# A change to a kernel

A Trainium2 kernel in raw Bass. Each change is traced through the code before it is run; then its result is given, and at the end why.

## The inputs

From the reference program:

~~~python
D_MODEL = 1024
BATCH = 1
SEQ = 1024
DEPTH = 2
N_EVEN = (DEPTH + 1) // 2
N_ODD = DEPTH // 2
NORM_EPS = 1e-5
GLA_HEADS = 4
GLA_DK = 64
GLA_DV = 128
GLA_KEY = GLA_HEADS * GLA_DK
GLA_VAL = GLA_HEADS * GLA_DV
GLA_GATE_RANK = 16
GLA_GATE_NORMALIZER = 16.0
GLA_CHUNK = 64
RWKV_HEADS = 8
RWKV_HEAD = 64
RWKV_W = RWKV_HEADS * RWKV_HEAD
RWKV_DECAY_RANK = 64
RWKV_A_RANK = 64
RWKV_LN_EPS = 64e-5
RWKV_SHIFT = 3 * RWKV_W + RWKV_DECAY_RANK + RWKV_A_RANK
MIX0 = GLA_VAL + RWKV_W
SPLIT0 = [GLA_KEY, 2 * GLA_KEY, 2 * GLA_KEY + GLA_VAL,
          2 * GLA_KEY + GLA_VAL + GLA_GATE_RANK,
          2 * GLA_KEY + GLA_VAL + GLA_GATE_RANK + RWKV_SHIFT]
IN0 = 2 * GLA_KEY + GLA_VAL + GLA_GATE_RANK + RWKV_SHIFT + MIX0
SPLIT_RWKV = [RWKV_W, 2 * RWKV_W, 3 * RWKV_W, 3 * RWKV_W + RWKV_DECAY_RANK]
SWA_Q_HEADS = 16
SWA_KV_HEADS = 4
SWA_GROUP = SWA_Q_HEADS // SWA_KV_HEADS
SWA_HEAD = 64
WINDOW = 128
ROPE_DIMS = SWA_HEAD // 4
ROPE_THETA = 500000.0
def setup_inputs(seed: int = 0) -> dict:
    key = jax.random.key(seed)
    ks = jax.random.split(key, 24)
    f32 = jnp.float32
    nrm = lambda k, s: jax.random.normal(k, s, f32)
    return {
        "x": nrm(ks[0], (BATCH, SEQ, D_MODEL)),
        "norm_w": 1.0 + 0.02 * nrm(ks[1], (DEPTH, D_MODEL)),
        "w_in0": nrm(ks[2], (N_EVEN, D_MODEL, IN0)) * D_MODEL ** -0.5,
        "gla_gk_up": nrm(ks[3], (N_EVEN, GLA_GATE_RANK, GLA_KEY)) * GLA_GATE_RANK ** -0.5,
        "gla_gk_bias": 0.1 * nrm(ks[4], (N_EVEN, GLA_KEY)),
        "gla_norm_w": 1.0 + 0.02 * nrm(ks[5], (N_EVEN, GLA_DV)),
        "rwkv_mu": jax.random.uniform(ks[6], (N_EVEN, RWKV_SHIFT), f32),
        "rwkv_w0": jax.random.uniform(ks[7], (N_EVEN, RWKV_W), f32, -4.0, 1.0),
        "rwkv_w_up": nrm(ks[8], (N_EVEN, RWKV_DECAY_RANK, RWKV_W)) * 0.5 * RWKV_DECAY_RANK ** -0.5,
        "rwkv_a0": 0.2 * nrm(ks[9], (N_EVEN, RWKV_W)),
        "rwkv_a_up": nrm(ks[10], (N_EVEN, RWKV_A_RANK, RWKV_W)) * 0.5 * RWKV_A_RANK ** -0.5,
        "rwkv_k_k": 0.85 + 0.05 * nrm(ks[11], (N_EVEN, RWKV_W)),
        "rwkv_k_a": 1.0 + 0.05 * nrm(ks[12], (N_EVEN, RWKV_W)),
        "rwkv_r_k": 0.1 * nrm(ks[13], (N_EVEN, RWKV_HEADS, RWKV_HEAD)),
        "rwkv_ln_w": 1.0 + 0.02 * nrm(ks[14], (N_EVEN, RWKV_W)),
        "rwkv_ln_b": 0.02 * nrm(ks[15], (N_EVEN, RWKV_W)),
        "w_out0": nrm(ks[16], (N_EVEN, MIX0, D_MODEL)) * MIX0 ** -0.5,
        "w_in1": nrm(ks[17], (N_ODD, D_MODEL, IN1)) * D_MODEL ** -0.5,
        "b_in1": 0.02 * nrm(ks[18], (N_ODD, SWA_QKV)),
        "attn_sinks": 0.5 * nrm(ks[19], (N_ODD, SWA_Q_HEADS)),
        "w_out1": nrm(ks[20], (N_ODD, MIX1, D_MODEL)) * MIX1 ** -0.5,
        "b_out1": 0.02 * nrm(ks[21], (N_ODD, D_MODEL)),
        "final_norm_w": 1.0 + 0.02 * nrm(ks[22], (D_MODEL,)),
    }
def setup_inputs(seed=0):
    import zlib
    import numpy as np
    out = dict(_drawn_inputs(seed))
    spreads = {}
    factors = {'gla_gk_bias': 3.512,
     'gla_norm_w': 101.02,
     'rwkv_w_up': 3.812,
     'rwkv_k_k': 71.96,
     'rwkv_k_a': 2.891,
     'rwkv_ln_w': 128.466,
     'rwkv_ln_b': 118.995,
     'b_in1': 106.64,
     'attn_sinks': 200.0,
     'b_out1': 47.891,
     'final_norm_w': 22.606,
     'rwkv_r_k': 8.0,
     'w_in1': 4.582,
     'w_out1': 4.341}
    for name, (base, spread) in spreads.items():
        noise = np.random.default_rng([zlib.crc32(name.encode()), seed]).standard_normal(out[name].shape)
        drawn = base * np.exp(spread * noise) if base else spread * noise
        out[name] = __import__('jax').numpy.asarray(drawn.astype(out[name].dtype))
    for name, factor in factors.items():
        out[name] = (out[name] * factor).astype(out[name].dtype)
    return out
~~~

## The kernel

This version passes the check below. Parts that the changes do not touch are left out, as marked.

~~~python
from contextlib import ExitStack
import concourse.bass as bass
from concourse import mybir
F = mybir.dt.float32
I32 = mybir.dt.int32
ALU = mybir.AluOpType
ACT = mybir.ActivationFunctionType
AX = mybir.AxisListType
ds = bass.ds
P = 128
T = 1024
D = 1024
KT = D // P
TT = T // P
C = 64
NC = T // C
HB = 512
PAIRS = 4
GP = 2
LEVELS = 6
EPS = 1e-5
# ... lines 22 to 25 left out
Q_TILES = 8
NEG = -1.0e30
# ... lines 28 to 34 left out
NPAR = _at
# ... lines 36 to 42 left out
def trunk(nc, x, w0t, wup, gkup, wout0, w1t, wv1, bv1, wout1, par, bout1, fnorm, ident_d, istack_d, bdones_d,
          maska_d, scan_d, maskd_d, maskb_d, cos_d, sin_d, band_d, out):
    root = ExitStack()
    with root:
        def sb(name, shape, dt=F, ctx=root):
            return ctx.enter_context(nc.sbuf_tensor(name, shape, dt))
        def sem(name):
            return root.enter_context(nc.semaphore(name))
        PS = [root.enter_context(nc.psum_tensor(f"ps{i}", [P, HB], F)) for i in range(8)]
        par_sb = sb("par", [P, NPAR])
        ident = sb("ident", [P, P])
        istack = sb("istack", [P, C])
        small = sb("small", [P, 64])
        def col(name, i=0, n=1):
            return par_sb[:, _COLS[name] + i:_COLS[name] + i + n]
        const_in = sem("const_in")
        const2_in = sem("const2_in")
        row_in = [sem(f"row_in{t}") for t in range(TT)]
        turns = [0]
        norms, norm_sems = [0], {}
# ... lines 63 to 70 stand in the diff
                norm_sems.update((n, sem("norm_" + n)) for n in
                                 "squared rooted inverted scaled turned kept_act kept_dve eps_set".split())
            squared, rooted, inverted, scaled, turned, kept_act, kept_dve, eps_set = norm_sems.values()
            r, g0 = TT * again, 2 * TT * again
            ms, sd, rs, eps = small[:, 0:8], small[:, 8:16], small[:, 16:24], small[:, 24:25]
# ... lines 76 to 82 stand in the diff
                        extra_load(sp)
# ... lines 84 to 92 stand in the diff
                        act.wait_ge(squared, r + t + 1)
                        act.activation(sd[:, t:t + 1], ms[:, t:t + 1], ACT.Sqrt, bias=eps, scale=1.0 / D).then_inc(rooted, 1)
                    act.wait_ge(const_in, 16 * 3)
                    for g in range(1, 16, 2):
                        half, k = divmod(g, KT)
                        act.wait_ge(turned, g0 + g + 1)
                        act.activation(dst[:, k, half * HB:(half + 1) * HB], PS[g % 4][:], ACT.Copy,
                                       scale=col(norm_name, k)).then_inc(kept_act, 1)
# ... lines 101 to 107 stand in the diff
                        dve.tensor_scalar(normed[:, t, :], rows[:, t, :], rs[:, t:t + 1], None, ALU.mult).then_inc(scaled, 1)
                        if t == 3:
                            dve.wait_ge(const_in, 16 * 3)
                    for g in range(0, 16, 2):
                        half, k = divmod(g, KT)
                        dve.wait_ge(turned, g0 + g + 1)
                        dve.tensor_scalar(dst[:, k, half * HB:(half + 1) * HB], PS[g % 4][:], col(norm_name, k), None,
                                          ALU.mult).then_inc(kept_dve, 1)
                @block.tensor
                def _(pe):
# ... lines 118 to 124 stand in the diff
                        for j in range(4):
# ... lines 126 to 225 stand in the diff
    nrm, cum, e2, e1a = (GV[:, i, :] for i in range(4))
    nka, mid = small[:, 32:36], small[:, 40:56]
    tile_bank = [PS[0:2], PS[2:4]]
    tile_done = sem("tile_done")
    tile_kept = sem("tile_kept")
    mixed = sem("mixed")
    xw_tanh = sem("xw_tanh")
    low_done = sem("low_done")
# ... lines 234 to 242 left out
    chain = sem("p0_chain")
# ... lines 244 to 252 left out
    with nc.Block() as block:
        @block.sync
        def _(sp):
            with sp.Fori(1, W0_TILES // 2) as i:
                for n in range(2):
                    sp.wait_ge(tile_done, 2 * i + (n - 1))
                    sp.sem_inc(step, 1)
                    sp.dma_start(WB[:, n], w0t[ds(2 * i + n, 1)].rearrange("o p k c -> (o p) k c")).then_inc(w_in[n], 16)
        @block.tensor
        def _(pe):
            def tile(n, par, turn=None):
                pe.wait_ge(w_in[par], 16 * (n // 2 if turn is None else turn) + 16)
                if not isinstance(n, int) or n >= 2:
                    pe.wait_ge(tile_kept, n - 1)
                for h in range(2):
                    for k in range(KT):
                        last = pe.matmul(tile_bank[par][h][:], WB[:, par, k, :], HN[:, k, h * HB:(h + 1) * HB],
                                         start=(k == 0), stop=(k == KT - 1))
                last.then_inc(tile_done, 1)
            tile(0, 0)
            tile(1, 1)
            pe.wait_ge(const_in, 16 * 4)
# ... lines 275 to 375 left out
            def link(ins):
                count[0] += 1
                ins.then_inc(chain, 1)
                dve.wait_ge(chain, count[0])
# ... lines 380 to 440 left out
def chunks0(nc, sb, sem, ctx, PS, AR, BK, VT, QK, GV, G, GG, small, ident, istack, maska_d, maskd_d, maskb_d):
    def buf(name, shape, dt=F):
        return sb(name, shape, dt, ctx=ctx)
# ... lines 444 to 462 left out
    GQS, GKS = (buf(n, [P, GP, 2, C]) for n in ("GQS", "GKS"))
    GVS = buf("GVS", [P, GP, 2, C])
    GA = buf("GA", [P, GP, 2, C])
    GVT, GS, GO = (buf(n, [P, GP, P]) for n in ("GVT", "GS", "GO"))
# ... lines 467 to 474 left out
    def after(eng, name, n, plain=False):
# ... lines 476 to 481 left out
    with nc.Block() as block:
        @block.sync
        def _(sp):
            sp.dma_start(maska[:], maska_d).then_inc(s["masks_in"], 16)
            sp.dma_start(maskd[:], maskd_d).then_inc(s["masks_in"], 16)
            sp.dma_start(maskb[:], maskb_d).then_inc(s["masks_in"], 16)
# ... lines 488 to 614 left out
        def _(dve):
# ... lines 616 to 632 left out
            def normalise(n):
# ... lines 634 to 640 left out
                for h, rows in halves():
                    ins = dve.tensor_tensor(OB[rows, :, h, :], OC[rows], lsd[rows].unsqueeze(2).to_broadcast([C, PAIRS, C]),
                                            ALU.mult)
                ins.then_inc(s["ob_kept"], 1)
            def body(c, apply=True):
                b = PS[0][:].rearrange("p (q a t) -> p q a t", q=PAIRS, a=2)
                def mask_to(dst, src, kind, done):
                    for h, rows in halves():
                        ins = dve.tensor_tensor(dst[rows, kind, :, h, :], src[rows, :, kind],
# ... lines 650 to 721 left out
        def _(act):
# ... lines 723 to 742 left out
            def body(c, apply=True, last=False):
                if apply:
                    keep_u(c)
                for l in range(1, LEVELS):
# ... lines 747 to 764 left out
                    if l == 4:
# ... lines 766 to 774 left out
                        act.activation(grs, gss, ACT.Sqrt, scale=1.0 / P, bias=geps).then_inc(s["g_rooted"], 1)
                after(act, "g_ot", c + 1)
                keep(GV[:, :, ds(c * C, C)], PS[7][:, 0:GP * P].rearrange("p (q t) -> p q t", t=C), "g_out_kept")
            act.wait_ge(s["joints_set"], 1)
            act.wait_ge(s["staged_zero"], 1)
            stage_a(0)
            body(0, apply=False)
            with act.Fori(1, NC - 1) as c:
                body(c)
            body(NC - 1, last=True)
            keep_u(NC)
            root(NC)
# ... lines 787 to 910 stand in the diff
    chain = sem("p1_chain")
    step = sem("p1_step")
    bqs = small[:, 32:40]
    swap = [8 + i for i in range(8)] + list(range(8)) + list(range(16, 32))
# ... lines 915 to 922 stand in the diff
                    sp.sem_inc(step, 1)
                    sp.dma_start(W1[:, n], w1t[ds(2 * i + n, 1)].rearrange("o p k c -> (o p) k c")).then_inc(w_in[n], 16)
        @block.tensor
        def _(pe):
            pe.wait_ge(rope_in, 64)
            for t in range(TT):
                if t >= 2:
                    pe.wait_ge(v_kept, t - 1)
                for k in range(KT):
                    last = pe.matmul(PS[4 + t % 2][:, 0:256], HN[:, k, t * P:(t + 1) * P], WV[:, k, :],
                                     start=(k == 0), stop=(k == KT - 1))
                last.then_inc(v_done, 1)
            def tile(n, par, turn):
                pe.wait_ge(w_in[par], 16 * turn + 16)
                if not isinstance(n, int):
                    pe.wait_ge(tile_kept, n - 1)
                for h in range(2):
                    for k in range(KT):
                        last = pe.matmul(PS[2 * par + h][:], W1[:, par, k, :], HN[:, k, h * HB:(h + 1) * HB],
                                         start=(k == 0), stop=(k == KT - 1))
                last.then_inc(tile_done, 1)
# ... lines 944 to 949 left out
        def _(act):
            def keep(n, dst, func, **kw):
                act.wait_ge(tile_done, n + 1)
                for h in range(2):
                    ins = act.activation(dst[:, h * HB:(h + 1) * HB], PS[2 * (n % 2) + h][:], func, **kw)
                ins.then_inc(tile_kept, 1)
            act.wait_ge(bq, 1)
            for j in range(Q_TILES):
                keep(W1_Q + j, QT[:, j, :], ACT.Identity, scale=GLA_SCALE, bias=bqs[:, j:j + 1])
            for j in range(2):
                keep(W1_K + j, KTT[:, j, P:], ACT.Identity, bias=col("b_k", j))
            for j in range(KT):
                keep(W1_GATE + j, SG1[:, j, :], ACT.Silu)
        @block.vector
        def _(dve):
            count = [0]
            def link(ins):
                count[0] += 1
                ins.then_inc(chain, 1)
                dve.wait_ge(chain, count[0])
            dve.tensor_scalar(bqs, col("b_q", 0, 8), GLA_SCALE, None, ALU.mult).then_inc(bq, 1)
            dve.memset(KTT[:, :, 0:P], 0.0)
            dve.memset(V1[:, 0, :], 0.0)
            dve.wait_ge(rope_in, 64)
            for t in range(TT):
                dve.wait_ge(v_done, t + 1)
                dve.tensor_tensor(V1[:, t + 1, :], PS[4 + t % 2][:, 0:256], BV[:], ALU.add).then_inc(v_kept, 1)
            for j in range(Q_TILES + 2):
                x = QT[:, j, :] if j < Q_TILES else KTT[:, j - Q_TILES, P:]
                dve.wait_ge(tile_kept, j + 1)
                link(dve.stream_shuffle(SW[:], x, swap))
# ... lines 981 to 1000 stand in the diff
    STEPS = Q_TILES * NB
    with nc.Block() as block:
        def after(eng, name, n, plain=False):
            if not isinstance(n, int) or n > 0:
                eng.wait_ge(s[name], n)
                if plain:
                    eng.sem_inc(s["step"], 1)
        def there(i, count):
            return not isinstance(i, int) or 0 <= i < count
        def over_blocks(eng, body, drain=True):
            for n in range(2):
                body(n, n, 0, range(Q_TILES))
            with eng.Fori(1, NB // 2) as i:
                for n in range(2):
                    body(2 * i + n, n, i, range(Q_TILES))
            if drain:
# ... lines 1017 to 1028 stand in the diff
                after(pe, "scored", g - 1)
                for a in range(2):
                    rows = slice(a * C, (a + 1) * C)
                    last = pe.matmul(PS[2 * (j % 2) + a][:, 0:2 * P], QS[rows, u, j, :], KS2[rows, u, j // 4, :],
                                     start=True, stop=True)
                last.then_inc(s["s_prod"], 1)
            def turn_probs(t, j):
                after(pe, "exped", t + 1)
                after(pe, "pt_kept", t - 1)
                for a in range(2):
                    for b in range(2):
                        last = pe.transpose(PS[4 + j % 2][:, (2 * a + b) * P:(2 * a + b + 1) * P],
                                            PR[:, j % 2, a, b * P:(b + 1) * P], ident[:])
                last.then_inc(s["turned"], 1)
            def values(t, j, n, half):
# ... lines 1044 to 1046 left out
                for a in range(2):
                    kv = 2 * (j // 4) + a
                    for b in range(2):
                        last = pe.matmul(PS[6 + j // HT][:, (j % HT) * P + a * C:(j % HT) * P + (a + 1) * C],
# ... lines 1051 to 1053 left out
                last.then_inc(s["pv_done"], 1)
            def turn_output(half, b):
                after(pe, "o_kept", half + 1)
                for j in range(HT):
                    last = pe.transpose(PS[6 + b][:, j * P:(j + 1) * P], OS[:, HT * b + j, :], ident[:])
                last.then_inc(s["o_turned"], 1)
# ... lines 1060 to 1075 left out
        def _(act):
            def body(n, u, turn, steps):
                for j in steps:
                    g = Q_TILES * n + j
                    if not there(g, STEPS):
                        continue
                    after(act, "scored", g + 1)
                    after(act, "turned", g - 1)
                    for a in range(2):
                        h = 2 * j + a
                        ins = act.activation(PR[:, j % 2, a, :], SC[:, j % 2, a, :], ACT.Exp, scale=-1.0, bias=nm[:, h:h + 1],
                                             accum_out=rs[:, h:h + 1])
                    ins.then_inc(s["exped"], 1)
                    if j % HT == HT - 1:
                        half, hs = 2 * n + j // HT, slice(2 * (j + 1 - HT), 2 * (j + 1))
                        after(act, "es_in", half + 1)
                        act.activation(es[:, hs], es[:, hs], ACT.Exp).then_inc(s["es_exp"], 1)
            over_blocks(act, body)
        @block.vector
        def _(dve):
            def heads(b):
                return slice(2 * HT * b, 2 * HT * (b + 1))
            def mask_and_max(g, j, first):
# ... lines 1099 to 1105 left out
                ins.then_inc(s["scored"], 1)
            def sink_logits(half, b):
                after(dve, "scored", HT * (half + 1))
                dve.tensor_tensor(es[:, heads(b)], nm[:, heads(b)], nsink[:, heads(b)], ALU.subtract
                                  ).then_inc(s["es_in"], 1)
            def keep_probs(t, j):
                after(dve, "turned", t + 1)
                after(dve, "pv_done", t - 1)
                dve.tensor_copy(PT[:, j % 2].rearrange("p a k -> p (a k)"), PS[4 + j % 2][:]).then_inc(s["pt_kept"], 1)
            def denominators(half, b):
                after(dve, "es_exp", half + 1)
                dve.tensor_tensor(es[:, heads(b)], es[:, heads(b)], rs[:, heads(b)], ALU.add).then_inc(s["es_added"], 1)
                dve.wait_ge(s["es_added"], half + 1)
                dve.reciprocal(es[:, heads(b)], es[:, heads(b)]).then_inc(s["es_ready"], 1)
            def divide(half, b):
                after(dve, "es_ready", half + 1)
                after(dve, "pv_done", HT * (half + 1))
                dve.tensor_tensor(OS[:, HT * b:HT * (b + 1), :].rearrange("p j (a v) -> p (j a) v", a=2),
                                  PS[6 + b][:].rearrange("p (h v) -> p h v", v=C),
                                  es[:, heads(b)].unsqueeze(2).to_broadcast([P, 2 * HT, C]), ALU.mult
                                  ).then_inc(s["o_kept"], 1)
            def gate(half, b, n):
                after(dve, "o_turned", half + 1)
                sg = SG1[:, HT * b:HT * (b + 1), ds(n * P, P)]
                dve.tensor_tensor(sg, sg, PS[6 + b][:].rearrange("p (j q) -> p j q", j=HT), ALU.mult
                                  ).then_inc(s["gated"], 1)
            def body(n, u, turn, steps):
                for j in steps:
                    g, half = Q_TILES * n + j, 2 * n + j // HT
# ... lines 1135 to 1137 left out
                            sink_logits(half, j // HT)
                    if there(g - 2, STEPS):
                        keep_probs(g - 2, (j - 2) % Q_TILES)
                    if j % HT == 1 and there(half - 1, 2 * NB):
                        denominators(half - 1, 1 - j // HT)
                    if j % HT == HT - 1 and there(half - 1, 2 * NB):
                        divide(half - 1, 1 - j // HT)
                    if j % HT == 1 and there(half - 2, 2 * NB):
# ... lines 1146 to 1152 stand in the diff
    f = {k: np.ascontiguousarray(v) for k, v in inputs.items()}
    def tiles(w, cols):
        out = np.zeros((len(cols), P, KT, P), np.float32)
        for i, c in enumerate(cols):
            out[i, :, :, :len(c)] = w[:, c].reshape(KT, P, len(c)).transpose(1, 0, 2)
        return out
    def run(a, n=P):
        return list(range(a, a + n))
# ... lines 1161 to 1165 left out
    w0t = tiles(f["w_in0"][0], cols)
# ... lines 1167 to 1173 left out
    w1t = tiles(w1, [order[i * P:(i + 1) * P] for i in range(8)] + [run(kq + i * P) for i in range(2)]
                + [[gq1 + o for o in order[i * P:(i + 1) * P]] for i in range(8)])
    wv1 = np.ascontiguousarray(w1[:, vq:vq + 256].reshape(KT, P, 256).transpose(1, 0, 2))
    wout0 = np.ascontiguousarray(f["w_out0"][0].reshape(KT, P, D).transpose(1, 0, 2))
    wout1 = np.ascontiguousarray(f["w_out1"][0][order].reshape(KT, P, D).transpose(1, 0, 2))
    wup = np.zeros((P, 2, PAIRS * P), np.float32)
    wup[:C, 0], wup[C:, 1] = f["rwkv_w_up"][0], f["rwkv_a_up"][0]
    wup = wup.reshape(P, 2 * PAIRS * P)
    b_in = f["b_in1"][0]
# ... lines 1183 to 1189 left out
    par = np.zeros((P, NPAR), np.float32)
# ... lines 1191 to 1196 left out
    ident = np.eye(P, dtype=np.float32)
    istack = (t[:, None] == np.arange(C)).astype(np.float32)
    bdones = (h[:, None] == h[None, :]).astype(np.float32)
    cc = np.arange(C)
    maska = np.stack([t[:, None] < cc, t[:, None] <= cc], 1).astype(np.float32)
    scanm = np.broadcast_to((np.arange(T) % C != 0).astype(np.float32), (P, T)).copy()
# ... lines 1203 to 1222 left out
    band = np.stack([np.where(inside & (j >= P), 0.0, NEG), np.where(inside, 0.0, NEG)], 1).astype(np.float32)
# ... lines 1224 to 1243 left out
~~~

## The check

Each version is built for the chip and then run in the instruction-level simulator with its race detector on. The run must end, and the outputs must be finite and agree with the reference within bounds. A version can fail by a data race, a semaphore race, a deadlock, NaN or inf, wrong values, a read of memory that it has not written, or a refusal by the build. The simulator fills memory that was never written with NaN and refuses most reads of bytes that still belong to an earlier tile.

## Change 1, to the kernel above

~~~diff
--- before.py
+++ after.py
@@ -63,8 +63,8 @@
         def row_turn():
             turns[0] += 1
             return turns[0]
-        def norm_transpose(rows, normed, scratch, dst, norm_name, load=None, extra_load=None, next_loads=None):
-            turn = row_turn()
+        def norm_transpose(rows, normed, scratch, dst, norm_name, load=None, extra_load=None):
+            turn = row_turn() if load is not None else 0
             again = norms[0]
             norms[0] += 1
             if not again:
@@ -76,7 +76,7 @@
             with nc.Block() as block:
                 @block.sync
                 def _(sp):
-                    if load is not None:
+                    if rows is not None:
                         for t in range(TT):
                             sp.dma_start(rows[:, t, :], load[:, t, :]).then_inc(row_in[t], 16)
                     if extra_load:
@@ -84,9 +84,8 @@
                 @block.scalar
                 def _(act):
                     act.wait_ge(eps_set, again + 1)
-                    for t in range(TT):
-                        if load is not None:
-                            act.wait_ge(row_in[t], 16 * turn)
+                    for t in range(TT if rows is not None else 0):
+                        act.wait_ge(row_in[t], 16 * turn)
                         if t:
                             act.wait_ge(squared, r + t)
                         act.activation(scratch, rows[:, t, :], ACT.Square, accum_out=ms[:, t:t + 1]).then_inc(squared, 1)
@@ -101,7 +100,7 @@
                 @block.vector
                 def _(dve):
                     dve.memset(eps, EPS).then_inc(eps_set, 1)
-                    for t in range(TT):
+                    for t in range(TT if rows is not None else 0):
                         dve.wait_ge(rooted, r + t + 1)
                         dve.reciprocal(rs[:, t:t + 1], sd[:, t:t + 1]).then_inc(inverted, 1)
                         dve.wait_ge(inverted, r + t + 1)
@@ -118,7 +117,7 @@
                     pe.wait_ge(const_in, 16 * 3)
                     for g in range(16):
                         half, k = divmod(g, KT)
-                        if g % KT == 0:
+                        if g % KT == 0 and rows is not None:
                             pe.wait_ge(scaled, r + 4 * half + 4)
                         if g >= 4:
                             pe.wait_ge(kept_act if g % 2 else kept_dve, r + (g - 4) // 2 + 1)
@@ -126,100 +125,81 @@
                             last = pe.transpose(PS[g % 4][:, j * P:(j + 1) * P],
                                                 normed[:, 4 * half + j, k * P:(k + 1) * P], ident[:])
                         last.then_inc(turned, 1)
-        layer0 = ExitStack()
-        with layer0:
-            AR = sb("AR", [P, 2, PAIRS, T], ctx=layer0)
-            BK = sb("BK", [P, 2, PAIRS, T], ctx=layer0)
-            VT = sb("VT", [P, PAIRS, T], ctx=layer0)
-            QK = sb("QK", [P, 2, GP, T], ctx=layer0)
-            GV = sb("GV", [P, 4, T], ctx=layer0)
-            SG = sb("SG", [P, KT, T], ctx=layer0)
-            bdones = sb("bdones", [P, P], ctx=layer0)
-            G = sb("G", [P, PAIRS, NC], ctx=layer0)
-            GG = sb("GG", [P, GP, NC], ctx=layer0)
-            half1 = ExitStack()
-            with half1:
-                HN = sb("HN", [P, KT, T], ctx=half1)
-                WB = sb("WB", [P, 2, KT, P], ctx=half1)
-                scanm = sb("scanm", [P, T], ctx=half1)
-                RAW = sb("RAW", [P, 2, T + 1], ctx=half1)
-                wup_sb = VT[:, 3, :]
-                gk_sb = sb("gk_sb", [16, 256], ctx=half1)
-                w_in = [sem("w_in0"), sem("w_in1")]
-                def const_loads(sp):
-                    for n in range(2):
-                        sp.dma_start(WB[:, n], w0t[n]).then_inc(w_in[n], 16)
-                    sp.dma_start(bdones[:], bdones_d).then_inc(const2_in, 16)
-                    sp.dma_start(scanm[:], scan_d).then_inc(const2_in, 16)
-                    sp.dma_start(gk_sb[:], gkup).then_inc(const2_in, 16)
-                    sp.dma_start(wup_sb, wup).then_inc(const2_in, 16)
-                with nc.Block() as block:
-                    @block.sync
-                    def _(sp):
-                        sp.dma_start(par_sb[:], par).then_inc(const_in, 16)
-                        sp.dma_start(ident[:], ident_d).then_inc(const_in, 16)
-                        sp.dma_start(istack[:], istack_d).then_inc(const_in, 16)
-                x_rows = AR[:, :, :, :].rearrange("p a b t -> p (a b) t")
-                norm_transpose(x_rows, x_rows, BK[:, 0, 0, :], HN, "norm0",
-                               load=x.rearrange("(t p) d -> p t d", p=P), extra_load=const_loads)
-                project0(nc, sem, PS, HN, WB, wup_sb, gk_sb, RAW, scanm, AR, BK, VT, QK, GV, SG, bdones, G, GG,
-                         small, w0t, col, const2_in, w_in)
-            loop = ExitStack()
-            with loop:
-                chunks0(nc, sb, sem, loop, PS, AR, BK, VT, QK, GV, G, GG, small, ident, istack, maska_d, maskd_d,
-                        maskb_d)
-            tail = ExitStack()
-            with tail:
-                mix0(nc, sb, sem, tail, PS, AR, BK, VT, GV, SG, bdones, col)
-            H1 = sb("H1", [P, TT, D], ctx=layer0)
-            WO = BK[:, :, :, :].rearrange("p a b t -> p (a b) t")
-            XR = AR[:, :, :, :].rearrange("p a b t -> p (a b) t")
-            out_project(nc, sem, "o0", PS, SG, WO, XR, H1, wout0, x.rearrange("(t p) d -> p t d", p=P), None,
-                        row_in=row_in, turn=row_turn())
-            h1_dram = nc.dram_tensor("h1_dram", (P, TT, D), F, kind="Internal").ap()
-            h1_out = sem("h1_out")
+        AR = sb("AR", [P, 2, PAIRS, T])
+        BK = sb("BK", [P, 2, PAIRS, T])
+        VQ = sb("VQ", [P, KT, T])
+        VT = VQ[:, 0:PAIRS, :]
+        QK = VQ[:, PAIRS:, :].rearrange("p (a q) t -> p a q t", a=2)
+        GV = sb("GV", [P, 4, T])
+        SG = sb("SG", [P, KT, T])
+        bdones = sb("bdones", [P, P])
+        G = sb("G", [P, PAIRS, NC])
+        GG = sb("GG", [P, GP, NC])
+        ar_tiles, bk_tiles = (b[:, :, :, :].rearrange("p a b t -> p (a b) t") for b in (AR, BK))
+        half1 = ExitStack()
+        with half1:
+            HN = sb("HN", [P, KT, T], ctx=half1)
+            WB = sb("WB", [P, 2, KT, P], ctx=half1)
+            scanm = sb("scanm", [P, T], ctx=half1)
+            RAW = sb("RAW", [P, 2, T + 1], ctx=half1)
+            wup_sb = VT[:, 3, :]
+            gk_sb = sb("gk_sb", [16, 256], ctx=half1)
+            w_in = [sem("w_in0"), sem("w_in1")]
+            def const_loads(sp):
+                for n in range(2):
+                    sp.dma_start(WB[:, n], w0t[n]).then_inc(w_in[n], 16)
+                sp.dma_start(bdones[:], bdones_d).then_inc(const2_in, 16)
+                sp.dma_start(scanm[:], scan_d).then_inc(const2_in, 16)
+                sp.dma_start(gk_sb[:], gkup).then_inc(const2_in, 16)
+                sp.dma_start(wup_sb, wup).then_inc(const2_in, 16)
             with nc.Block() as block:
                 @block.sync
                 def _(sp):
-                    sp.dma_start(h1_dram, H1[:]).then_inc(h1_out, 16)
-                    sp.wait_ge(h1_out, 16)
-        layer1 = ExitStack()
-        with layer1:
-            H = sb("H", [P, TT, D], ctx=layer1)
-            QT = sb("QT", [P, Q_TILES, T], ctx=layer1)
-            KTT = sb("KTT", [P, 2, T + P], ctx=layer1)
-            V1 = sb("V1", [P, TT + 1, 256], ctx=layer1)
-            SG1 = sb("SG1", [P, KT, T], ctx=layer1)
-            HN1 = sb("HN1", [P, KT, T], ctx=layer1)
-            proj = ExitStack()
-            with proj:
-                W1 = sb("W1", [P, 2, KT, P], ctx=proj)
-                COS = sb("COS", [P, T], ctx=proj)
-                SIN = sb("SIN", [P, T], ctx=proj)
-                SW = sb("SW", [P, T], ctx=proj)
-                WV = sb("WV", [P, KT, 256], ctx=proj)
-                BV = sb("BV", [P, 256], ctx=proj)
-                rope_in = sem("rope_in")
-                def rope_loads(sp):
-                    sp.dma_start(COS[:], cos_d).then_inc(rope_in, 16)
-                    sp.dma_start(SIN[:], sin_d).then_inc(rope_in, 16)
-                    sp.dma_start(WV[:], wv1).then_inc(rope_in, 16)
-                    sp.dma_start(BV[:], bv1).then_inc(rope_in, 16)
-                norm_transpose(H, QT, SG1[:, 0, :], HN1, "norm1", load=h1_dram, extra_load=rope_loads)
-                project1(nc, sem, PS, HN1, W1, COS, SIN, SW, WV, BV, QT, KTT, V1, SG1, small, w1t,
-                         col, rope_in)
-            att = ExitStack()
-            with att:
-                attend(nc, sb, sem, att, PS, QT, KTT, V1, SG1, band_d, small, col, ident)
-            outp = ExitStack()
-            with outp:
-                WO1 = HN1
-                BO = sb("BO", [P, D], ctx=outp)
-                FN = sb("FN", [P, D], ctx=outp)
-                SQ = sb("SQ", [P, D], ctx=outp)
-                out_project(nc, sem, "o1", PS, SG1, WO1, H, QT, wout1, None, (BO, bout1),
-                            dict(fn=FN, fnorm=fnorm, small=small, scratch=SQ[:],
-                                 out=out.rearrange("(t p) d -> p t d", p=P)))
+                    sp.dma_start(par_sb[:], par).then_inc(const_in, 16)
+                    sp.dma_start(ident[:], ident_d).then_inc(const_in, 16)
+                    sp.dma_start(istack[:], istack_d).then_inc(const_in, 16)
+            norm_transpose(ar_tiles, ar_tiles, BK[:, 0, 0, :], HN, "norm0",
+                           load=x.rearrange("(t p) d -> p t d", p=P), extra_load=const_loads)
+            project0(nc, sem, PS, HN, WB, wup_sb, gk_sb, RAW, scanm, AR, BK, VT, QK, GV, SG, bdones, G, GG,
+                     small, w0t, col, const2_in, w_in)
+        wo_in = sem("wo_in")
+        loop = ExitStack()
+        with loop:
+            chunks0(nc, sb, sem, loop, PS, AR, BK, VT, QK, GV, G, GG, small, ident, istack, maska_d, maskd_d,
+                    maskb_d)
+        H1 = sb("H1", [P, TT, D])
+        COS, SIN, SW, BO, FN, SQ = (sb(n, [P, T]) for n in ("COS", "SIN", "SW", "BO", "FN", "SQ"))
+        BV = sb("BV", [P, 256])
+        band = sb("band", [P, 2, 2 * P])
+        W1, WV = (GV[:, 2 * i:2 * i + 2, :].rearrange("p a t -> p (a t)") for i in range(2))
+        W1 = W1.rearrange("p (n k c) -> p n k c", n=2, k=KT)
+        WV = WV.rearrange("p (k c) -> p k c", k=KT)
+        rope_in, later_in = sem("rope_in"), sem("later_in")
+        w1_in = [sem("p1_w_in0"), sem("p1_w_in1")]
+        def next_loads(sp):
+            sp.dma_start(WV, wv1).then_inc(rope_in, 16)
+            for n in range(2):
+                sp.dma_start(W1[:, n], w1t[n]).then_inc(w1_in[n], 16)
+            for dst, src in ((COS, cos_d), (SIN, sin_d), (BV, bv1)):
+                sp.dma_start(dst[:], src).then_inc(rope_in, 16)
+            for dst, src in ((band, band_d), (BO, bout1), (FN, fnorm)):
+                sp.dma_start(dst[:], src).then_inc(later_in, 16)
+        mix_and_out_project(nc, sem, PS, AR, BK, VT, GV, SG, bdones, col, small, wout0,
+                            x.rearrange("(t p) d -> p t d", p=P), ar_tiles, bk_tiles, H1, VQ, SQ, wo_in, row_in,
+                            row_turn(), next_loads)
+        HN1, QT, SG1 = bk_tiles, ar_tiles, VQ
+        space = SG[:, :, :].rearrange("p k t -> p (k t)")
+        KTT = space[:, 0:2 * (T + P)].rearrange("p (j t) -> p j t", j=2)
+        space = space[:, 2 * (T + P):]
+        V1 = space[:, 0:(TT + 1) * 256].rearrange("p (t v) -> p t v", v=256)
+        space = space[:, (TT + 1) * 256:]
+        norm_transpose(None, VQ, None, HN1, "norm1")
+        project1(nc, sem, PS, HN1, W1, COS, SIN, SW, WV, BV, QT, KTT, V1, SG1, small, w1t, col, rope_in, w1_in)
+        wo1_in = sem("wo1_in")
+        attend(nc, sb, sem, root, PS, QT, KTT, V1, SG1, band, later_in, small, col, ident, space, GV,
+               HN1, wout1, wo1_in)
+        out_project(nc, sem, PS, SG1, HN1, H1, QT, (BO, FN), small, SQ[:], out.rearrange("(t p) d -> p t d", p=P),
+                    wo1_in)
 def project0(nc, sem, PS, HN, WB, wup_sb, gk_sb, RAW, scanm, AR, BK, VT, QK, GV, SG, bdones, G, GG, small, w0t,
              col, const_in, w_in):
     mixd, kmix, kk, sq = (QK[:, i // 2, i % 2, :] for i in range(4))
@@ -787,124 +767,160 @@
             keep_output(NC)
 def dense(bank, n):
     return bank[:, 0:n * C].rearrange("p (q t) -> p q t", t=C)
-def mix0(nc, sb, sem, ctx, PS, AR, BK, VT, GV, SG, bdones, col):
-    rk_done = sem("m0_rk")
-    summed = sem("m0_sum")
-    chain = sem("m0_chain")
-    read = sem("m0_read")
+def mix_and_out_project(nc, sem, PS, AR, BK, VT, GV, SG, bdones, col, small, w_dram, x_dram, XR, W, H1, normed_rows,
+                        scratch, w_in, row_in, turn, next_loads):
+    names = ("w_rest_in rk summed affine bonus chain gla_gated gated done added squared rooted inverted normed eps_set")
+    s = {n: sem("m_" + n) for n in names.split()}
+    AHEAD = 3
+    ms, sd, rs, eps = small[:, 0:8], small[:, 8:16], small[:, 16:24], small[:, 24:25]
     with nc.Block() as block:
+        @block.sync
+        def _(sp):
+            for h in range(2):
+                sp.dma_start(W[:, 0:4, h * HB:(h + 1) * HB], w_dram[:, 0:4, h * HB:(h + 1) * HB]).then_inc(w_in, 16)
+            sp.wait_ge(s["rk"], PAIRS)
+            sp.dma_start(W[:, 4:8, :], w_dram[:, 4:8, :]).then_inc(s["w_rest_in"], 16)
+            sp.wait_ge(s["gated"], PAIRS)
+            for t in range(TT):
+                sp.dma_start(XR[:, t, :], x_dram[:, t, :]).then_inc(row_in[t], 16)
+            next_loads(sp)
         @block.tensor
         def _(pe):
+            def products(t, ks):
+                for h in range(2):
+                    for k in ks:
+                        last = pe.matmul(PS[2 * (t % 4) + h][:], SG[:, k, t * P:(t + 1) * P], W[:, k, h * HB:(h + 1) * HB],
+                                         start=(k == 0), stop=(k == KT - 1))
+                return last
+            def sums(p):
+                pe.wait_ge(s["rk"], p + 1)
+                if p:
+                    pe.wait_ge(s["bonus"], p)
+                for h in range(2):
+                    last = pe.matmul(PS[6 + h][:], bdones[:], AR[:, 1, p, h * HB:(h + 1) * HB], start=True, stop=True)
+                last.then_inc(s["summed"], 1)
+            pe.wait_ge(w_in, 32)
+            pe.wait_ge(s["gla_gated"], 1)
+            for t in range(AHEAD):
+                products(t, range(4))
+                sums(t)
+            sums(PAIRS - 1)
+            pe.wait_ge(s["w_rest_in"], 16)
+            pe.wait_ge(s["gated"], PAIRS)
+            for t in range(TT):
+                if t >= 4:
+                    pe.wait_ge(s["added"], t - 3)
+                products(t, range(4, KT) if t < AHEAD else range(KT)).then_inc(s["done"], 1)
+        @block.scalar
+        def _(act):
             for p in range(PAIRS):
-                pe.wait_ge(rk_done, p + 1)
-                if p >= 2:
-                    pe.wait_ge(read, p - 1)
-                for h in range(2):
-                    last = pe.matmul(PS[2 * (p % 2) + h][:], bdones[:], AR[:, 1, p, h * HB:(h + 1) * HB],
-                                     start=True, stop=True)
-                last.then_inc(summed, 1)
+                o = AR[:, 0, p, :]
+                act.activation(o, o, ACT.Identity, scale=col("ln_w", p), bias=col("ln_b", p)).then_inc(s["affine"], 1)
+            act.wait_ge(s["eps_set"], 1)
+            for t in range(TT):
+                act.wait_ge(s["added"], t + 1)
+                if t:
+                    act.wait_ge(s["squared"], t)
+                act.activation(scratch[:], H1[:, t, :], ACT.Square, accum_out=ms[:, t:t + 1]).then_inc(s["squared"], 1)
+                act.wait_ge(s["squared"], t + 1)
+                act.activation(sd[:, t:t + 1], ms[:, t:t + 1], ACT.Sqrt, bias=eps, scale=1.0 / D).then_inc(s["rooted"], 1)
         @block.vector
         def _(dve):
             count = [0]
             def link(ins):
                 count[0] += 1
-                ins.then_inc(chain, 1)
-                dve.wait_ge(chain, count[0])
+                ins.then_inc(s["chain"], 1)
+                dve.wait_ge(s["chain"], count[0])
+            dve.memset(eps, EPS).then_inc(s["eps_set"], 1)
+            for j in range(4):
+                ins = dve.scalar_tensor_tensor(out=SG[:, j, :], in0=GV[:, j, :], scalar=col("gla_norm"),
+                                               in1=SG[:, j, :], op0=ALU.mult, op1=ALU.mult)
+            ins.then_inc(s["gla_gated"], 1)
             for p in range(PAIRS):
                 r = AR[:, 1, p, :]
                 dve.scalar_tensor_tensor(out=r, in0=r, scalar=col("r_k", p), in1=BK[:, 1, p, :], op0=ALU.mult,
-                                         op1=ALU.mult).then_inc(rk_done, 1)
-            for j in range(4):
-                dve.scalar_tensor_tensor(out=SG[:, j, :], in0=GV[:, j, :], scalar=col("gla_norm"), in1=SG[:, j, :],
-                                         op0=ALU.mult, op1=ALU.mult)
+                                         op1=ALU.mult).then_inc(s["rk"], 1)
             for p in range(PAIRS):
                 o = AR[:, 0, p, :]
-                link(dve.tensor_scalar(o, o, col("ln_w", p), col("ln_b", p), ALU.mult, ALU.add))
-                dve.wait_ge(summed, p + 1)
+                dve.wait_ge(s["summed"], p + 1)
                 for h in range(2):
                     v = VT[:, p, h * HB:(h + 1) * HB]
-                    ins = dve.tensor_tensor(v, v, PS[2 * (p % 2) + h][:], ALU.mult)
-                ins.then_inc(read, 1)
-                dve.wait_ge(read, p + 1)
+                    ins = dve.tensor_tensor(v, v, PS[6 + h][:], ALU.mult)
+                ins.then_inc(s["bonus"], 1)
+                dve.wait_ge(s["bonus"], p + 1)
+                dve.wait_ge(s["affine"], p + 1)
                 link(dve.tensor_tensor(o, o, VT[:, p, :], ALU.add))
-                link(dve.tensor_tensor(SG[:, 4 + p, :], SG[:, 4 + p, :], o, ALU.mult))
-def out_project(nc, sem, tag, PS, A, W, R, dst, w_dram, r_dram, bias, final=None, row_in=None, turn=0):
-    w_in, b_in = sem(f"{tag}_w_in"), sem(f"{tag}_b_in")
-    done = sem(f"{tag}_done")
-    biased = sem(f"{tag}_biased")
-    added = sem(f"{tag}_added")
-    squared, rooted = sem(f"{tag}_squared"), sem(f"{tag}_rooted")
-    chain, normed, stored = sem(f"{tag}_chain"), sem(f"{tag}_normed"), sem(f"{tag}_stored")
+                dve.tensor_tensor(SG[:, 4 + p, :], SG[:, 4 + p, :], o, ALU.mult).then_inc(s["gated"], 1)
+            def norm(t):
+                dve.wait_ge(s["rooted"], t + 1)
+                dve.reciprocal(rs[:, t:t + 1], sd[:, t:t + 1]).then_inc(s["inverted"], 1)
+                dve.wait_ge(s["inverted"], t + 1)
+                dve.tensor_scalar(normed_rows[:, t, :], H1[:, t, :], rs[:, t:t + 1], None, ALU.mult
+                                  ).then_inc(s["normed"], 1)
+            dve.wait_ge(s["gated"], PAIRS)
+            for t in range(TT):
+                dve.wait_ge(row_in[t], 16 * turn)
+                dve.wait_ge(s["done"], t + 1)
+                for h in range(2):
+                    ins = dve.tensor_tensor(H1[:, t, h * HB:(h + 1) * HB], PS[2 * (t % 4) + h][:],
+                                            XR[:, t, h * HB:(h + 1) * HB], ALU.add)
+                ins.then_inc(s["added"], 1)
+                if t:
+                    norm(t - 1)
+            norm(TT - 1)
+def out_project(nc, sem, PS, A, W, R, dst, tables, small, scratch, out, w_in):
+    BO, FN = tables
+    names = "done biased added squared rooted chain normed stored"
+    s = {n: sem("o1_" + n) for n in names.split()}
+    ms, sd, eps = (small[:, i:j] for i, j in ((0, 8), (8, 16), (24, 25)))
     with nc.Block() as block:
         @block.sync
         def _(sp):
-            for k in range(KT):
-                sp.dma_start(W[:, k, :], w_dram[:, k, :]).then_inc(w_in, 16)
-            if bias:
-                sp.dma_start(bias[0][:], bias[1]).then_inc(b_in, 16)
-            if final:
-                sp.dma_start(final["fn"][:], final["fnorm"]).then_inc(b_in, 16)
-            if r_dram is not None:
-                for t in range(TT):
-                    sp.dma_start(R[:, t, :], r_dram[:, t, :]).then_inc(row_in[t], 16)
-            if final:
-                for t in range(TT):
-                    sp.wait_ge(normed, t + 1)
-                    sp.dma_start(final["out"][:, t, :], dst[:, t, :]).then_inc(stored, 16)
-                sp.wait_ge(stored, 16 * TT)
+            for t in range(TT):
+                sp.wait_ge(s["normed"], t + 1)
+                sp.dma_start(out[:, t, :], dst[:, t, :]).then_inc(s["stored"], 16)
+            sp.wait_ge(s["stored"], 16 * TT)
         @block.tensor
         def _(pe):
-            pe.wait_ge(w_in, 16 * KT)
+            pe.wait_ge(w_in, 16)
             for t in range(TT):
                 if t >= 4:
-                    pe.wait_ge(added, t - 3)
+                    pe.wait_ge(s["added"], t - 3)
                 for h in range(2):
                     for k in range(KT):
                         last = pe.matmul(PS[2 * (t % 4) + h][:], A[:, k, t * P:(t + 1) * P], W[:, k, h * HB:(h + 1) * HB],
                                          start=(k == 0), stop=(k == KT - 1))
-                last.then_inc(done, 1)
+                last.then_inc(s["done"], 1)
         @block.gpsimd
         def _(pool):
-            if bias:
-                pool.wait_ge(b_in, 32)
-                for t in range(TT):
-                    pool.tensor_tensor(R[:, t, :], R[:, t, :], bias[0][:], ALU.add).then_inc(biased, 1)
+            for t in range(TT):
+                pool.tensor_tensor(R[:, t, :], R[:, t, :], BO[:], ALU.add).then_inc(s["biased"], 1)
         @block.scalar
         def _(act):
-            if final:
-                ms, sd, eps = (final["small"][:, i:j] for i, j in ((0, 8), (8, 16), (24, 25)))
-                for t in range(TT):
-                    act.wait_ge(added, t + 1)
-                    act.activation(final["scratch"], dst[:, t, :], ACT.Square, accum_out=ms[:, t:t + 1]).then_inc(squared, 1)
-                    act.wait_ge(squared, t + 1)
-                    act.activation(sd[:, t:t + 1], ms[:, t:t + 1], ACT.Sqrt, bias=eps, scale=1.0 / D).then_inc(rooted, 1)
+            for t in range(TT):
+                act.wait_ge(s["added"], t + 1)
+                act.activation(scratch, dst[:, t, :], ACT.Square, accum_out=ms[:, t:t + 1]).then_inc(s["squared"], 1)
+                act.wait_ge(s["squared"], t + 1)
+                act.activation(sd[:, t:t + 1], ms[:, t:t + 1], ACT.Sqrt, bias=eps, scale=1.0 / D).then_inc(s["rooted"], 1)
         @block.vector
         def _(dve):
             def finish(t):
-                sd = final["small"][:, 8 + t:9 + t]
-                dve.wait_ge(rooted, t + 1)
-                dve.reciprocal(sd, sd).then_inc(chain, 1)
-                dve.wait_ge(chain, t + 1)
-                dve.scalar_tensor_tensor(out=dst[:, t, :], in0=dst[:, t, :], scalar=sd, in1=final["fn"][:], op0=ALU.mult,
-                                         op1=ALU.mult).then_inc(normed, 1)
-            if final:
-                dve.wait_ge(b_in, 32)
+                dve.wait_ge(s["rooted"], t + 1)
+                dve.reciprocal(sd[:, t:t + 1], sd[:, t:t + 1]).then_inc(s["chain"], 1)
+                dve.wait_ge(s["chain"], t + 1)
+                dve.scalar_tensor_tensor(out=dst[:, t, :], in0=dst[:, t, :], scalar=sd[:, t:t + 1], in1=FN[:],
+                                         op0=ALU.mult, op1=ALU.mult).then_inc(s["normed"], 1)
             for t in range(TT):
-                if bias:
-                    dve.wait_ge(biased, t + 1)
-                if r_dram is not None:
-                    dve.wait_ge(row_in[t], 16 * turn)
-                dve.wait_ge(done, t + 1)
+                dve.wait_ge(s["biased"], t + 1)
+                dve.wait_ge(s["done"], t + 1)
                 for h in range(2):
                     ins = dve.tensor_tensor(dst[:, t, h * HB:(h + 1) * HB], PS[2 * (t % 4) + h][:],
                                             R[:, t, h * HB:(h + 1) * HB], ALU.add)
-                ins.then_inc(added, 1)
-                if final and t:
+                ins.then_inc(s["added"], 1)
+                if t:
                     finish(t - 1)
-            if final:
-                finish(TT - 1)
-def project1(nc, sem, PS, HN, W1, COS, SIN, SW, WV, BV, QT, KTT, V1, SG1, small, w1t, col, rope_in):
-    w_in = [sem("p1_w_in0"), sem("p1_w_in1")]
+            finish(TT - 1)
+def project1(nc, sem, PS, HN, W1, COS, SIN, SW, WV, BV, QT, KTT, V1, SG1, small, w1t, col, rope_in, w_in):
     tile_done, tile_kept = sem("p1_tile_done"), sem("p1_tile_kept")
     v_done, v_kept = sem("p1_v_done"), sem("p1_v_kept")
     bq = sem("p1_bq")
@@ -915,8 +931,6 @@
     with nc.Block() as block:
         @block.sync
         def _(sp):
-            for n in range(2):
-                sp.dma_start(W1[:, n], w1t[n]).then_inc(w_in[n], 16)
             with sp.Fori(1, W1_TILES // 2) as i:
                 for n in range(2):
                     sp.wait_ge(tile_done, 2 * i + (n - 1))
@@ -981,20 +995,19 @@
                 link(dve.tensor_tensor(SW[:], SW[:], SIN[:], ALU.mult))
                 link(dve.tensor_tensor(x, x, COS[:], ALU.mult))
                 link(dve.tensor_tensor(x, x, SW[:], ALU.add))
-def attend(nc, sb, sem, ctx, PS, QT, KTT, V1, SG1, band_d, small, col, ident):
-    def buf(name, shape, dt=F):
-        return sb(name, shape, dt, ctx=ctx)
+def attend(nc, sb, sem, ctx, PS, QT, KTT, V1, SG1, band, band_in, small, col, ident, space, space2, next_w, w_dram,
+           next_w_in):
+    def part(free, n):
+        return free[:, n * Q_TILES * P:(n + 1) * Q_TILES * P]
     NB = T // P
-    band = buf("band", [P, 2, 2 * P])
-    QS = buf("QS", [P, 2, Q_TILES, P])
-    KS2 = buf("KS2", [P, 2, 2, 2 * P])
-    SC = buf("SC", [P, 2, 2, 2 * P])
-    PR = buf("PR", [P, 2, 2, 2 * P])
-    PT = buf("PT", [P, 2, 2, 2 * P])
-    OS = buf("OS", [P, Q_TILES, P])
-    nm, rs, es = buf("nm", [P, 16]), buf("rs_", [P, 16]), buf("es", [P, 16])
-    nsink = buf("nsink", [P, 16])
-    names = ("band_in q_in0 q_in1 s_prod scored exped turned pt_kept pv_done o_kept o_turned gated es_in es_exp "
+    space2 = space2[:, :, :].rearrange("p k t -> p (k t)")
+    QS = space[:, 0:2 * Q_TILES * P].rearrange("p (u j q) -> p u j q", u=2, j=Q_TILES)
+    KS2 = part(space, 2).rearrange("p (u j k) -> p u j k", u=2, j=2)
+    SC, PR, PT = (part(space2, n).rearrange("p (u a k) -> p u a k", u=2, a=2) for n in range(3))
+    OS = part(space2, 3).rearrange("p (j q) -> p j q", j=Q_TILES)
+    nm, rs, es = (sb(n, [P, 16], F, ctx=ctx) for n in ("nm", "rs_", "es"))
+    nsink = sb("nsink", [P, 16], F, ctx=ctx)
+    names = ("q_in0 q_in1 s_prod scored exped turned pt_kept pv_done o_kept o_turned gated es_in es_exp "
              "es_added es_ready step setup")
     s = {n: sem("a_" + n) for n in names.split()}
     HT = Q_TILES // 2
@@ -1017,12 +1030,12 @@
                 body(NB, 0, 0, range(HT + 2))
         @block.sync
         def _(sp):
-            sp.dma_start(band[:], band_d).then_inc(s["band_in"], 16)
             def body(n, u, turn, steps):
                 after(sp, "s_prod", Q_TILES * (n - 1), plain=True)
                 sp.dma_start(QS[:, u], QT[:, :, ds(n * P, P)]).then_inc(s[f"q_in{u}"], 16)
                 sp.dma_start(KS2[:, u], KTT[:, :, ds(n * P, 2 * P)]).then_inc(s[f"q_in{u}"], 16)
             over_blocks(sp, body, drain=False)
+            sp.dma_start(next_w[:], w_dram).then_inc(next_w_in, 16)
         @block.tensor
         def _(pe):
             def scores(g, j, u):
@@ -1146,7 +1159,7 @@
                         gate(half - 2, j // HT, n - 1)
             dve.tensor_scalar(nsink[:], col("sinks", 0, 16), -1.0, None, ALU.mult).then_inc(s["setup"], 1)
             dve.wait_ge(s["setup"], 1)
-            dve.wait_ge(s["band_in"], 16)
+            dve.wait_ge(band_in, 48)
             over_blocks(dve, body)
 def _layout(inputs):
     import numpy as np
~~~

### Trace

1. Hunks in order.
- `norm_transpose`: `turn` only with `load`; the load, square and scale loops and the `scaled` wait are gated on `rows is not None`.
- `trunk`: layer-0 buffers move to `root`; VT and QK become views of VQ; `h1_dram` goes; H1, COS, SIN, SW, BO, FN, SQ, BV and band are allocated after `chunks0`; W1 and WV alias GV; HN1 is BK, QT is AR, SG1 is VQ; KTT, V1 and `space` alias SG.
- `mix_and_out_project`: merges mix0, the first output projection and the norm; PS[0..7]; 16 new semaphores.
- `out_project`: final layer only, one `w_in` wait of 16, `b_in` gone.
- `project1`: first W1 loads move to `next_loads`.
- `attend`: QS and KS2 in SG; SC, PR, PT and OS in GV; a DMA of wout1 into BK; `band_in` wait of 48.

2. SBUF space in fp32 words per partition.
- AR, BK, VQ, SG, H1: 5 × 8192 = 40960. GV: 4096. Six [P, T] tables: 6144.
- BV 256, band 512, bdones 128, ident 128, istack 64, small 64, G 32, GG 16, nm/rs/es/nsink 64: 1264.
- Total 52464 words = 209856 bytes, plus `par`.
- The Trainium skill, page "SBUF — State Buffer", gives about 208 KiB usable, leaving about 3136 bytes, or about 784 words.
- NPAR takes its value from lines left out. The visible columns (norm0 8, norm1 8, b_q 8, b_k 2, sinks 16, gla_norm 1, ln_w, ln_b, r_k 4 each) come to a few dozen words. It fits unless `par` exceeds about 784 words.
- During `half1` and `loop` the root set is unchanged in size, because VQ equals VT plus QK.

3. Aliases in SG. KTT takes 2 × 1152 = 2304 words and V1 takes 9 × 256 = 2304, leaving 3584. QS uses `space[0:2048]` and KS2 is `part(space, 2)` = 2048:3072, a shape of 2 × 2 × 256 = 1024. All in bounds. GV splits into four parts of 1024 for SC, PR, PT and OS. W1 is GV words 0:2048 (2 × 8 × 128) and WV is 2048:4096 (8 × 256).

4. Second `norm_transpose` counts. Here `again` = 1, r = 8, g0 = 16. The first call left `turned` = 16, `kept_act` = 8, `kept_dve` = 8.
- At g = 4 PE waits for `kept_dve` ≥ 9, given by the g = 0 copy, which waits for `turned` ≥ 17.
- At g = 15 PE waits for `kept_act` ≥ 14, given by the g = 11 copy.
- `eps_set` reaches 2 with the memset. `const_in` stays at 48.
- PE reads VQ, written by DVE in the previous block, so the block boundary orders them. The counts agree.

5. The W loads into BK. W[:, 0:4] is BK[:, 0], which this block does not otherwise touch, since the `rk` step reads BK[:, 1, p]. W[:, 4:8] is BK[:, 1] and is loaded after `sp.wait_ge(s["rk"], PAIRS)`, when all four reads are complete. The two `w_in` DMAs are waited together at 32.

6. PSUM accumulation. For t = 0, 1, 2, `products(t, range(4))` opens groups in banks 0–1, 2–3 and 4–5 with start at k = 0. `sums` writes only PS[6] and PS[7], so its starts clear no other bank's bits.
- Later k = 4..7 accumulate without start.
- t = 3 starts afresh in banks 6–7 after `gated` ≥ 4, which DVE reaches only after waiting for `bonus` ≥ 4, so its reads of PS[6+h] are finished.
- t = 4 reuses bank 0 after `added` ≥ 1; t = 7 reuses bank 6 after `added` ≥ 4.
- `sums(p)` waits for `bonus` ≥ p before overwriting.

7. Does the XR load overwrite AR too early? It waits for `gated` ≥ 4.
- PE's last read of AR[:, 1, 3] ends at `summed` = 4, which DVE waited for.
- ACT's in-place affine on AR[:, 0, p] is covered by `dve.wait_ge(s["affine"], p + 1)`.
- DVE's last read of `o` carries the `gated` increment itself.
- `row_in[t]` held 16 and `turn` is 2, so the wait is 32, met only by this load.

8. `next_loads` overwrites GV, which DVE read in the four gating instructions. They complete at `gla_gated`; PE waits on it before `sums`, DVE waits on `summed` before `gated`, and SP waits on `gated`. The chain orders the overwrite. None of these loads is waited on inside this block.
- `rope_in` gets WV, COS, SIN, BV = 64, and PE and DVE in `project1` wait for 64.
- `w1_in` is met in `tile` at 16·0 + 16.
- `later_in` gets 48, and DVE waits for it in `attend`.
- GpSimd's read of BO and DVE's read of FN come a block after that wait, so the loss of `b_in` is covered by the boundary.

9. Same-engine neighbours on DVE.
- `link` orders `o += VT` before the gate multiply.
- `norm(t)` writes VQ[:, t], and t = 0..3 is VT, read by the linked adds; `dve.wait_ge(s["gated"], PAIRS)` comes first.
- `norm` reads H1[:, t] after `rooted` ≥ t+1, which follows `added` through ACT.
- `rs` is guarded by `inverted`.
- On ACT, successive writes of `scratch` are separated by `squared`, and `eps` by `eps_set`.
- `gla_gated` and `added` ride on the last of several DVE instructions; the Trainium skill, page "PSUM — Partial Sum Buffer", calls the VectorE queue strict FIFO and says an engine-attached increment fires on completion.

10. Deadlock check. DVE issues gating and all `rk` without waits. `sums(0)` needs `rk` ≥ 1, DVE then gives `bonus` = 1, and so on to `gated` = 4. PE's `w_rest_in` needs only `rk`. In the t loop, `norm(t - 1)` needs `rooted` ≥ t, which needs `added` ≥ t, already issued. No cycle forms.

11. Values. HN1 = transpose(H1·rs) × norm1, as before. The residual R is H1 with BO added by GpSimd in SBUF, a legal operand. `dst` is AR, free after `attend`. SG1 in VQ is written by Silu in `project1`, a block after the transposes read VQ. The pads of KTT and V1 are memset by DVE. The final `eps` at small[:, 24:25] is set by the second `norm_transpose`.

12. The wout1 DMA into BK. HN1's last readers are in `project1`, one block earlier, and `attend` does not use BK. One DMA increments 16 and PE waits for 16 in `out_project`. SC, PR, PT and OS overwrite W1 and WV only after `project1`, whose tiles waited on each W1 load.

13. Weighing. No step led to a fault. The riskiest new access is the overwrite of GV and AR by DMAs inside the merged block, closed by `sp.wait_ge(s["gated"], PAIRS)` through the chains of steps 7 and 8. The remaining doubt is the space margin of about 3136 bytes against the unseen value of NPAR. The forecast is a pass.

Verdict before the run: it passes the check (chance of passing: 72 in 100).

### Result

The version passed the check.

## Why change 1 passed

A near version failed with a semaphore race:

~~~text
SemaphoreRace: SP (I-2092) increments semaphore 144:wo_in from 32 to 48 and is not ordered after PE (I-2114)'s wait for it >= 32, which can be met by SP (I-2089) (incremented it to 16), SP (I-2090) (incremented it to 32) and also by SP (I-2090) (incremented it to 32) and this update: on hardware the wait may pass after either.
~~~

From that version to this one:

~~~diff
--- before.py
+++ after.py
@@ -770,5 +770,5 @@
 def mix_and_out_project(nc, sem, PS, AR, BK, VT, GV, SG, bdones, col, small, w_dram, x_dram, XR, W, H1, normed_rows,
                         scratch, w_in, row_in, turn, next_loads):
-    names = ("rk summed affine bonus chain gla_gated gated done added squared rooted inverted normed eps_set")
+    names = ("w_rest_in rk summed affine bonus chain gla_gated gated done added squared rooted inverted normed eps_set")
     s = {n: sem("m_" + n) for n in names.split()}
     AHEAD = 3
@@ -780,5 +780,5 @@
                 sp.dma_start(W[:, 0:4, h * HB:(h + 1) * HB], w_dram[:, 0:4, h * HB:(h + 1) * HB]).then_inc(w_in, 16)
             sp.wait_ge(s["rk"], PAIRS)
-            sp.dma_start(W[:, 4:8, :], w_dram[:, 4:8, :]).then_inc(w_in, 16)
+            sp.dma_start(W[:, 4:8, :], w_dram[:, 4:8, :]).then_inc(s["w_rest_in"], 16)
             sp.wait_ge(s["gated"], PAIRS)
             for t in range(TT):
@@ -806,5 +806,5 @@
                 sums(t)
             sums(PAIRS - 1)
-            pe.wait_ge(w_in, 48)
+            pe.wait_ge(s["w_rest_in"], 16)
             pe.wait_ge(s["gated"], PAIRS)
             for t in range(TT):
~~~

The weakest place is the three loads of `wout0` into `W` inside the merged block. PE starts its early products after `pe.wait_ge(w_in, 32)`, while SP issues the third load, `W[:, 4:8, :]`, after `sp.wait_ge(s["rk"], PAIRS)`. DVE raises `rk` with no wait on PE, so nothing orders that load after PE's wait. In this version the load ends in `.then_inc(s["w_rest_in"], 16)`, so `wo_in` receives only two increments of 16, 32 is its full count, and the k = 4..7 products wait on `pe.wait_ge(s["w_rest_in"], 16)`.

In the near version the third load incremented `w_in` as well, and the second wait was for 48. The message names the outcome: SP (I-2092) takes `wo_in` from 32 to 48 and is not ordered after PE (I-2114)'s wait for 32, which I-2089 with I-2090 can meet, but also I-2090 with I-2092. By issue order I-2089 is likely the load of `W[:, 0:4, 0:HB]`, which PE could then read before it lands.

The rule comes from the message and from the Trainium skill, page "DMA: Bandwidth & Descriptors": completion is not FIFO per issuing engine, and a later DMA on a shared semaphore can fill the count of an earlier one. On a chip: not run.

The trace in hindsight. The forecast was right. Step 5 decided it: "The two `w_in` DMAs are waited together at 32" holds because the third load goes to `w_rest_in`, a line the step never quotes; step 10 names that semaphore only for deadlock.

Two steps hold false counts, and neither changes the verdict. Step 1 gives `mix_and_out_project` "16 new semaphores", but its `names` line lists 15; `wo_in` is made in `trunk`. Step 2 counts "G 32, GG 16", but `NC = T // C` is 16, so `G` of shape `[P, PAIRS, NC]` takes 64 words and `GG` of shape `[P, GP, NC]` takes 32. The small buffers then sum to 1312 words, the total is 52512 words or 210048 bytes, and the margin is about 2,800 bytes (about 700 words), not the 3136 of steps 2 and 13.

The pass settles the space doubt of step 2: the build accepted the allocation. Steps 4, 8, 11 and 12 assumed that a block boundary orders engines, which no printed line states; the race detector raised nothing there. Step 12 also rested on left-out lines of `attend` and `project1`. Step 13 ranked the GV and AR overwrites as riskiest, while the near version broke on the shared semaphore.

To carry over. When a load is split into DMAs that are waited for at different points, check that each wait value counts in full every DMA on that semaphore, except those ordered after the wait or after the increments that it counts. A later DMA that is not counted and is ordered after neither must be counted, ordered, or given a semaphore of its own.
